# A change to a kernel

A Trainium2 kernel in Tile. Each change is traced through the code before it is run; then its result is given, and at the end why.

## The inputs

From the reference program:

~~~python
D_MODEL = 1024
BATCH = 1
SEQ = 512
DEPTH = 1
HEAD_DIM = 128
DN_HEADS = D_MODEL // 256
DN_WIDTH = DN_HEADS * HEAD_DIM
CONV_WIDTH = 4
CHUNK = 64
SWA_GROUPS = ((128, 1), (512, 4), (2048, 16))
N_GROUPS = 3
SWA_HEADS = D_MODEL // 256
SWA_WIDTH = SWA_HEADS * HEAD_DIM
ROPE_DIM = HEAD_DIM // 4
ROPE_THETA = 500000.0
N_BRANCHES = 2
EPS = 1e-6
NEG_INF = -1e30
IN_SIZES = (3 * DN_WIDTH, DN_WIDTH, DN_HEADS, DN_HEADS,
            N_GROUPS * SWA_WIDTH, N_GROUPS * SWA_WIDTH, N_GROUPS * SWA_WIDTH, SWA_WIDTH,
            N_BRANCHES * D_MODEL)
IN_COLS = sum(IN_SIZES)
DEPTH_2 = 2
N_MEM = 256
GRID_W = 64
Q_BLOCK = 128
NEG_INF_2 = -1e30
D_FF = 2816
MLA_HEADS = 8
MLA_Q_LORA = 256
MLA_KV_LORA = 128
MLA_NOPE = 64
MLA_ROPE = 32
MLA_QK = MLA_NOPE + MLA_ROPE
MLA_V = 64
ROPE_THETA_2 = 10000.0
SWA_HEADS_2 = 4
SWA_KV_HEADS = 2
SWA_GROUP = SWA_HEADS_2 // SWA_KV_HEADS
SWA_DH = 64
SWA_WINDOW = 128
NA_HEADS = 4
NA_DH = 64
NA_KR = 8
NA_KC = 16
MEM_HEADS = 4
def setup_inputs(seed=0):
    out = dict(first_inputs(seed))
    for name, value in second_inputs(seed + 1).items():
        if name != "x":
            out[name + "_2"] = value
    return out
def setup_inputs(seed=0):
    import zlib
    import numpy as np
    out = dict(_drawn_inputs(seed))
    spreads = {}
    factors = {'norm_w': 3.901,
     'dn_dt_bias': 8.0,
     'dn_norm_w': 5.719,
     'q_norm_w': 8.0,
     'k_norm_w': 8.0,
     'ffn1_norm_2': 4.515,
     'mla_q_norm_2': 6.844,
     'mla_kv_norm_2': 3.129,
     'mla_q_gain_2': 6.515,
     'mla_k_gain_2': 6.236,
     'swa_q_gain_2': 8.0,
     'swa_k_gain_2': 8.0,
     'swa_sink_2': 6.525,
     'na_q_gain_2': 8.0,
     'na_k_gain_2': 8.0,
     'mem_norm_x_2': 8.0,
     'mem_norm_m_2': 8.0,
     'mem_q_gain_2': 8.0,
     'mem_k_gain_2': 8.0,
     'ffn2_norm_2': 7.004}
    for name, (base, spread) in spreads.items():
        noise = np.random.default_rng([zlib.crc32(name.encode()), seed]).standard_normal(out[name].shape)
        drawn = base * np.exp(spread * noise) if base else spread * noise
        out[name] = __import__('jax').numpy.asarray(drawn.astype(out[name].dtype))
    for name, factor in factors.items():
        out[name] = (out[name] * factor).astype(out[name].dtype)
    return out
~~~

## The kernel

This version passes the check below. Parts that the changes do not touch are left out, as marked.

~~~python
from contextlib import ExitStack
import numpy as np
import concourse.bass as bass
import concourse.tile as tile
from concourse import mybir
F32 = mybir.dt.float32
F32R = mybir.dt.float32r
BF16 = mybir.dt.bfloat16
AF = mybir.ActivationFunctionType
OP = mybir.AluOpType
AX = mybir.AxisListType
T = 512
D = 1024
KD = D // 128
# ... lines 15 to 17 left out
HFF = NFF // 2
EPS = 1e-6
NEG = -1e30
CH = 2176
# ... lines 22 to 26 left out
def _chunks(w, width):
    return np.stack([_ktile(w[:, i:i + width]) for i in range(0, w.shape[1], width)])
class Packer:
    def __init__(self):
        self.parts, self.at, self.n = [], {}, 0
    def add(self, name, a):
        a = np.asarray(a, np.float32).reshape(128, -1)
        self.at[name] = (self.n, a.shape[1])
# ... lines 35 to 37 left out
        return np.ascontiguousarray(np.concatenate(self.parts, axis=1))
# ... lines 39 to 51 left out
    parts = []
# ... lines 53 to 65 left out
    same = (a[:, None] // 64) == (a[None, :] // 64)
    parts = [np.where(same & (a[:, None] <= a[None, :]), 0.0, NEG)]
# ... lines 68 to 95 left out
def prep(I):
    I = {k: np.asarray(v) for k, v in I.items()}
    A = {}
# ... lines 99 to 105 left out
    for l in range(L2):
# ... lines 107 to 110 left out
        for n, d in (("mla", 64), ("swa", 64), ("na", 64), ("mem", 64)):
            for s in "qk":
# ... lines 113 to 117 left out
                else:
                    c = np.concatenate([g, g])
                p.add(f"{n}{s}g{l}", c[:, None])
        p.add(f"sink{l}", _rows(I["swa_sink_2"][l]))
    A["cst"] = p.array()
    P0 = p
    t = I["conv_w"][0][:, 0, :]
    p = Packer()
    p.add("conv", t.T.reshape(12, 128, 4).transpose(1, 0, 2))
    p.add("alog", _rows(np.tile(I["dn_a_log"][0], 4)))
    p.add("dt", _rows(np.tile(I["dn_dt_bias"][0], 4)))
    p.add("dng", _rows(I["dn_norm_w"][0]))
    p.add("qg", _rows(I["q_norm_w"][0].reshape(-1)))
    p.add("kg", _rows(I["k_norm_w"][0].reshape(-1)))
    a = np.arange(128)
    same = (a[:, None] // 64) == (a[None, :] // 64)
# ... lines 134 to 138 left out
    cc = np.concatenate([c, c], 1).reshape(128, 4, 32)
    ss = np.concatenate([-s, s], 1).reshape(128, 4, 32)
    p.add("cos", cc)
    p.add("sin", ss)
# ... lines 143 to 147 left out
    p.add("cos", np.concatenate([c, c], 1).reshape(4, 128, 32).transpose(1, 0, 2))
    p.add("sin", np.concatenate([-s, s], 1).reshape(4, 128, 32).transpose(1, 0, 2))
    A["c2"] = p.array()
    P2 = p
    w = I["w_in"][0]
    ba = np.zeros((D, 128), np.float32)
    ba[:, :8] = w[:, 2048:2056]
    A["w_ba"] = _ktile(ba)
    A["w_qkv"] = _chunks(w[:, :1536], 256)
    A["w_dnz"] = _chunks(w[:, 1536:2048], 256)
    o = 2056
    sw = w[:, o:o + 4608].reshape(D, 3, 3, 4, 128).transpose(0, 3, 1, 2, 4).reshape(D, 4608)
    A["w_swa"] = _chunks(sw, 256)
    o += 4608
    A["w_swz"] = _chunks(w[:, o:o + 512], 256)
    o += 512
    A["w_gate"] = _chunks(w[:, o:o + 2048], 256)
    A["w_bdn"] = _chunks(I["w_branch_dn"][0], 512)
    A["w_bsw"] = _chunks(I["w_branch_swa"][0], 512)
    A["w_out"] = _chunks(I["w_out"][0], 256)
    for l in range(L2):
        for n in ("ffn1", "ffn2"):
            w = I[f"{n}_w_in_2"][l]
            w = np.concatenate([w[:, :FF].reshape(D, NFF, 128), w[:, FF:].reshape(D, NFF, 128)], axis=2).reshape(D, -1)
            A[f"{n}_a{l}"] = _chunks(w, 256)
            w = I[f"{n}_w_out_2"][l]
            A[f"{n}_b{l}"] = np.concatenate([_chunks(w[:FF // 2], 128), _chunks(w[FF // 2:], 128)])
        w = I["w_mix_in_2"][l]
        A[f"mixq{l}"] = _ktile(w[:, :256])
        A[f"mixkv{l}"] = _ktile(w[:, 256:384])
        sq = w[:, 416:672].reshape(D, 4, 64)[:, [0, 2, 1, 3]].reshape(D, 256)
        za = np.concatenate([w[:, 384:416], sq, w[:, 672:928]], axis=1)
        A[f"mixA{l}"] = _chunks(za, 272)
        A[f"mixN{l}"] = _chunks(w[:, 928:], 256)
        w = I["mla_w_uq_2"][l]
        A[f"uq{l}"] = np.stack([_ktile(w[:, :384]), _ktile(w[:, 384:])])
        A[f"ukv{l}"] = I["mla_w_ukv_2"][l].reshape(128, 2, 4, 2, 64).transpose(1, 0, 3, 2, 4).reshape(2, 128, 512)
        w = I["w_mix_out_2"][l]
# ... lines 186 to 193 stand in the diff
    return A, (P0.at, P1.at, P2.at)
class Prog:
    def __init__(self, ctx, tc, A, at, O):
        self.tc, self.nc, self.A, self.at, self.O = tc, tc.nc, A, at, O
        P = lambda n, b, **k: ctx.enter_context(tc.tile_pool(name=n, bufs=b, **k))
        self.p_c = P("c", 1)
        self.p_w = P("w", 4)
        self.p_x = P("x", 4)
        self.p_h = P("h", 9)
        self.p_r = P("r", 1)
        self.p_b = P("b", 9)
        self.p_s = P("s", 4)
        self.ctx = ctx
        self.scope = None
        PS = bass.MemoryType.PSUM
        self.q_acc = P("acc", 3, space=PS)
        self.q_s = P("ss", 2, space=PS)
        self.q_t = P("st", 3, space=PS)
        self.due, self.clock, self.bg = [], 0, []
        self.room(768, raw=3, k=1, p=3, pt=2)
    def room(self, width, **pools):
        if self.scope:
            self.scope.close()
        self.scope = self.ctx.enter_context(ExitStack())
        self.width = width
        for name, bufs in pools.items():
            setattr(self, f"p_{name}", self.scope.enter_context(self.tc.tile_pool(name=f"{name}{width}", bufs=bufs)))
    def start(self):
        self.cst = self.const("cst", self.at[0])
        self.ident = self.c("ident")
        self.ones = self.c("ones")
        self.half = self.p_c.tile([128, 1], F32, name="half")
        self.nc.vector.memset(self.half, -0.5)
    def later(self, n, fn, *a):
        self.due.append((self.clock + n, len(self.due), fn, a))
    def tick(self, steps=1):
        self.clock += 1
        while True:
            run = [d for d in self.due if d[0] <= self.clock]
            if not run:
                break
            d = min(run, key=lambda d: d[0])
            self.due.remove(d)
            d[2](*d[3])
        for _ in range(steps):
            self.step()
    def step(self):
        while self.bg:
            try:
                next(self.bg[0])
                return True
            except StopIteration:
                self.bg.pop(0)
        return False
    def flush(self):
        while self.due:
            self.tick(0)
        while self.step():
            pass
    def const(self, name, at, pool=None):
        n = self.A[name].shape[1]
        t = (pool or self.p_c).tile([128, n], F32, name=name, tag=name)
        self.nc.sync.dma_start(t, self.A[name])
        return t, at
    def c(self, name, src=None):
        t, at = src or self.cst
        o, n = at[name]
        return t[:, o:o + n]
    def b(self, dt=F32):
        return self.p_b.tile([128, 512], dt, name="b", tag="b")
    def p(self):
        return self.p_p.tile([128, self.width], F32, name="p", tag="p")
    def pt(self, dt=F32):
        return self.p_pt.tile([128, self.width], dt, name="pt", tag="pt")
    def x4(self, dt=F32R):
        return self.p_x.tile([128, 4, 512], dt, name="x", tag="x")
    def h(self, dt=F32):
        return self.p_h.tile([128, 4, 512], dt, name="h", tag="h")
    def acc(self):
        return self.q_acc.tile([128, 512], F32, name="acc", tag="acc")
    def ss(self):
        return self.q_s.tile([128, 512], F32, name="ss", tag="ss")
    def st(self):
        return self.q_t.tile([128, 512], F32, name="st", tag="st")
# ... lines 278 to 284 stand in the diff
        per = k if k * c <= CH // 2 else -(-k // 2)
# ... lines 286 to 293 stand in the diff
                s = slice(i * m // parts, (i + 1) * m // parts)
                nc.scalar.activation(h[:, s], r[:, s], AF.Copy)
                low.tensor_tensor(l[:, s], r[:, s], h[:, s].bitcast(F32), op=OP.subtract)
            hi += [h[:, o:o + c] for o in range(0, m, c)]
            lo += [l[:, o:o + c] for o in range(0, m, c)]
        return hi, lo
    def split(self, src, hi, lo, scale=None):
        nc = self.nc
        if scale is None:
            nc.scalar.activation(hi, src, AF.Copy)
            nc.vector.tensor_tensor(lo, src, hi.bitcast(F32), op=OP.subtract)
        else:
            nc.scalar.activation(hi, src, AF.Copy, scale=scale)
            nc.vector.scalar_tensor_tensor(lo, src, scale, hi.bitcast(F32), op0=OP.mult, op1=OP.subtract)
    def gemm_f(self, ps, wh, wl, c0, c1, x, first=True, last=True):
        mm = self.nc.tensor.matmul
        n = len(x)
        for k, (xh, xl) in enumerate(x):
            a, b = wh[k][:, c0:c1], wl[k][:, c0:c1]
            mm(ps, a, xh, start=first and k == 0, stop=False)
            mm(ps, a, xl, start=False, stop=False)
            mm(ps, b, xh, start=False, stop=last and k == n - 1)
    def gemm_f2(self, pa, pb, wh, wl, c0, x, late=1):
        mm = self.nc.tensor.matmul
        n = len(x)
        for ks in (range(n - late), range(n - late, n)):
            for ps, c in ((pa, c0), (pb, c0 + 128)):
                for k in ks:
                    a, b = wh[k][:, c:c + 128], wl[k][:, c:c + 128]
                    mm(ps, a, x[k][0], start=k == 0, stop=False, skip_group_check=True)
                    mm(ps, a, x[k][1], start=False, stop=False, skip_group_check=True)
                    mm(ps, b, x[k][0], start=False, stop=k == n - 1, skip_group_check=True)
    def gemm_t(self, ps, x, sel, wh, wl, c0, c1, ks=None):
        mm = self.nc.tensor.matmul
        n = len(x)
        part = dict(skip_group_check=True) if ks else {}
        for k in ks or range(n):
            a, b = sel(x[k][0]), sel(x[k][1])
            mm(ps, a, wh[k][:, c0:c1], start=k == 0, stop=False, **part)
            mm(ps, a, wl[k][:, c0:c1], start=False, stop=False, **part)
            mm(ps, b, wh[k][:, c0:c1], start=False, stop=k == n - 1, **part)
    def turn(self, ps, src, n=4):
        for i in range(n):
            self.nc.tensor.transpose(ps[:, i * 128:(i + 1) * 128], src(i), self.ident)
    def rsqrt(self, out, ms, scale, eps=EPS):
        n = ms.shape[1]
        self.nc.vector.tensor_scalar(out, ms, scale, eps, op0=OP.mult, op1=OP.add)
        self.nc.gpsimd.tensor_tensor(out, out, self.half.to_broadcast([128, n]), op=OP.pow)
    def norm_split(self, xt, gain, out=None, n=T, parts_first=False):
        return Norm(self, xt, gain, out, n, parts_first)
    def col_sums(self, acc, sels):
        ps = self.st()
        for i, s in enumerate(sels):
            self.nc.tensor.matmul(ps[:, i:i + 1], s(acc), self.ones[:, 0:1], start=True, stop=True)
        return ps[:, :len(sels)]
    def row_ps(self, cols):
        ps = self.ss()
        for i in range(4):
            self.nc.tensor.matmul(ps[:, i * 128:(i + 1) * 128], cols[:, i:i + 1].to_broadcast([128, 128]),
                                  self.ident, start=True, stop=True)
        return ps
    def row(self, cols, R=None):
        ps = self.row_ps(cols)
        if R is None:
            R = self.p_r.tile([128, 512], F32, name="R", tag="R")
        self.nc.scalar.activation(R, ps, AF.Copy)
        return R
    def piped(self, items, lag=2):
        n = len(items)
        for i in range(n + lag + 1):
            for stage, j in ((1, i - lag), (0, i), (2, i - lag - 1)):
                if 0 <= j < n:
                    items[j][stage]()
            yield
    def pipe(self, items, lag=2, steps=1):
        for _ in self.piped(items, lag):
            self.tick(steps)
class Norm:
    def __init__(self, g, xt, gain, out=None, n=T, parts_first=False):
        self.g, self.acc, self.parts, self.n = g, None, [], n
        for k in range(KD):
            if out is None and k % 4 == 0:
                hi, lo = g.x4(), g.x4()
            xh, xl = out[k] if out else (hi[:, k % 4], lo[:, k % 4])
# ... lines 378 to 385 left out
    def add(self, acc, x, scale, engine=None):
        g, nc = self.g, self.g.nc
        sq = g.b()[:, :self.n]
# ... lines 389 to 394 left out
        (engine or nc.gpsimd).tensor_tensor(acc, acc, sq, op=OP.add)
        return acc
    def cols(self, extra=()):
        if self._rc is None:
            g = self.g
            sels = [nat(i) for i in range(self.n // 128)] + list(extra)
            self._rc = g.p_s.tile([128, 8], F32, name="rc", tag="rc", bufs=3)[:, :len(sels)]
            g.rsqrt(self._rc, g.col_sums(self.acc, sels), 1.0 / D)
        return self._rc
# ... lines 404 to 407 left out
def nat(i):
    return lambda t: t[:, i * 128:(i + 1) * 128]
# ... lines 410 to 413 left out
def bc(col, n):
    return col[:, :, None].to_broadcast([128, col.shape[1], n])
def tview(xt):
    return lambda k: xt[k // 4][:, k % 4]
def hs(h):
    return slice(h * 128, (h + 1) * 128)
def v3(t):
    return t.rearrange("p (h i) -> p h i", h=4)
def first_block(g):
    nc, A = g.nc, g.A
    xt = [g.h(), g.h()]
    X = tview(xt)
# ... lines 426 to 430 left out
    norm = g.norm_split(X, g.c("norm_w"), parts_first=True)
# ... lines 432 to 434 left out
    C = lambda n: g.c(n, c1)
# ... lines 436 to 450 left out
    def rates():
        rc = norm.cols([mod4(i) for i in range(4)])
        R = norm.row()
# ... lines 454 to 457 left out
        ps = g.st()
# ... lines 459 to 469 left out
        nc.scalar.activation(cv(T2), cv(T2), AF.Ln, bias=1.0)
# ... lines 471 to 473 left out
        ps = g.st()
# ... lines 475 to 479 left out
    qkv, sums = {}, {}
    def conv_tile(ps, which, h):
# ... lines 482 to 491 left out
        if which < 2:
            sq = g.b()
# ... lines 494 to 508 left out
    S = {}
# ... lines 510 to 544 left out
        ps = g.ss()
# ... lines 546 to 552 left out
        ps = g.ss()
# ... lines 554 to 578 left out
    for n, which in enumerate((0, 1, 2)):
        qkv[which] = g.h()
        for half in range(2):
            wh, wl = nw if n == 0 and half == 0 else g.chunk3(A["w_qkv"][which * 2 + half], 8, 1, nc.gpsimd)
# ... lines 583 to 591 left out
    rc, R = norm.cols(), norm.row()
# ... lines 593 to 600 left out
        ps = g.st()
        g.turn(ps, lambda h: N[:, hs(h)])
        nc.vector.tensor_tensor(v3(Ts[p]), v3(ps), CB("M1"), op=OP.mult)
        nc.vector.tensor_tensor(v3(Ts[p]), v3(Ts[p]), idb, op=OP.add)
        nc.gpsimd.tensor_tensor(v3(Us[p]), v3(N), CB("M1T"), op=OP.mult)
        nc.gpsimd.tensor_tensor(v3(Us[p]), v3(Us[p]), idb, op=OP.add)
# ... lines 607 to 615 left out
        ps = packed(g.ss(), b)
# ... lines 617 to 619 left out
    def inv_tu(p, b):
        X = Xs.pop(p)
# ... lines 622 to 648 left out
    for _ in inverse():
# ... lines 650 to 654 left out
        ps = g.ss()
# ... lines 656 to 661 left out
    def scan():
        St = None
        for p in range(4):
# ... lines 665 to 670 left out
            for c in range(2):
# ... lines 672 to 674 left out
                first, last = p == 0 and c == 0, p == 3 and c == 1
# ... lines 676 to 687 left out
                if not last:
                    pss = g.ss()
# ... lines 690 to 697 left out
                    nc.tensor.matmul(pso[r, hs(h)], S["at"][r, p, hc(h)], vn[r, hs(h)], start=first and h == 0, stop=True, skip_group_check=True)
                yield
            sq = g.b()
# ... lines 701 to 713 left out
        ps = g.st()
# ... lines 715 to 717 left out
    for half in range(2):
        wh, wl = g.chunk3(A["w_dnz"][half], 8)
        for p in range(4):
# ... lines 721 to 724 left out
            zv = z.rearrange("p (h d) -> p h d", h=2)
# ... lines 726 to 731 left out
    for half in range(2):
        wh, wl = g.chunk3(A["w_swz"][half], 8)
# ... lines 734 to 748 left out
    R = g.row(rc[:, 4:8])
    swT = g.h()
    def attn_first(hd, q4, k4, v4):
# ... lines 752 to 754 left out
        for r in range(4):
# ... lines 756 to 759 left out
            P = g.p()
# ... lines 761 to 780 left out
    gain = {0: C("qg").rearrange("p (g d) -> p g d", g=3), 1: C("kg").rearrange("p (g d) -> p g d", g=3)}
# ... lines 782 to 807 left out
    def place(ys, blocks, qk):
        for j in qk:
            hd, i = blocks[j]
            ps = g.st()
            g.turn(ps, lambda r: ys[r // 2].rearrange("p (r b d) -> p r b d", r=2, b=2)[:, r % 2, j])
            nc.scalar.activation(heads[hd][i // 3][:, i % 3], ps, AF.Copy)
    for ci in range(18):
        wh, wl = g.chunk3(A["w_swa"][ci], 8)
# ... lines 816 to 819 left out
        qk = [j for j in range(2) if blocks[j][1] < 6]
# ... lines 821 to 838 left out
    parts = {}
    def branch(i, src):
        hi, lo = g.h(F32R), g.h(F32R)
        for k in range(4):
            g.split(src[:, k], hi[:, k], lo[:, k])
        parts[i] = [(hi[:, k], lo[:, k]) for k in range(4)]
    sig = []
    for m in range(8):
        wh, wl = g.chunk3(A["w_gate"][m], 8)
# ... lines 848 to 863 left out
    for half in range(2):
        wd = g.chunk3(A["w_bdn"][half], 4)
        ws = g.chunk3(A["w_bsw"][half], 4)
        for j in range(4):
# ... lines 868 to 875 left out
            if j == 0:
                hi, lo = g.x4(), g.x4()
            mh, ml = hi[:, j], lo[:, j]
            g.split(a, mh, ml)
            merged.append((mh, ml))
    xt = [g.h(), g.h()]
    X = tview(xt)
    for k in range(KD):
        nc.sync.dma_start(X(k), A["x"][k])
    for m in range(4):
        wh, wl = g.chunk3(A["w_out"][m], 8)
        pa, pb = g.acc(), g.acc()
        g.gemm_f2(pa, pb, wh, wl, 0, merged, 2 if m == 0 else 1)
        for j, ps in enumerate((pa, pb)):
            xk = X(2 * m + j).rearrange("p (l r) -> p l r", r=4)
            nc.vector.tensor_tensor(xk, xk, ps.rearrange("p (r l) -> p l r", r=4), op=OP.add)
    return xt
def ffn(g, name, l, xt, x, row, done=None):
    nc, A = g.nc, g.A
    X = tview(xt)
    wa, wb = A[f"{name}_a{l}"], A[f"{name}_b{l}"]
    for half in range(2):
        hh, hl = [g.h(F32R) for _ in range(3)], [g.h(F32R) for _ in range(3)]
        hv = [(hh[f // 4][:, f % 4], hl[f // 4][:, f % 4]) for f in range(HFF)]
        for f in range(HFF):
            wh, wl = g.chunk3(wa[half * HFF + f], 8)
            pg, pu = g.acc(), g.ss()
            g.gemm_f2(pg, pu, wh, wl, 0, x) if half == 0 and f == 0 else (
                g.gemm_f(pg, wh, wl, 0, 128, x), g.gemm_f(pu, wh, wl, 128, 256, x))
            R = row()
# ... lines 906 to 910 left out
            g.split(t, *hv[f])
            g.tick()
        for d in range(KD):
            wh, wl = g.chunk3(wb[half * KD + d], HFF)
            cuts = (0, 256, T) if done and half and d == KD - 1 else (0, T)
            for c in map(slice, cuts, cuts[1:]):
                ps = g.ss()[:, c]
                g.gemm_f(ps, wh, wl, 0, 128, [(a[:, c], b[:, c]) for a, b in hv])
                nc.vector.scalar_tensor_tensor(X(d)[:, c], ps, 0.5, X(d)[:, c], op0=OP.mult, op1=OP.add)
                if done and half:
                    done(d, c)
            g.tick()
class Attn:
    def __init__(self, g, nh, d, qT, kT, v, o, window=None, bias=None, sink=None, done=None, by_head=False, per=1, order=None):
        self.g, self.nh, self.d, self.qT, self.kT, self.v, self.o = g, nh, d, qT, kT, v, o
        self.window, self.bias, self.sink, self.done, self.by_head = window, bias, sink, done, by_head
        self.st, self.per, self.step = {}, per, nh // per
        self.order = order
    def items(self):
        if self.order:
            st = lambda f, *a: (lambda: f(*a))
            o = self.order
            return [(st(self.scores2, i, o[j], o[j + 1]) if j % 2 == 0 else (lambda: None), st(self.turn, i, h), st(self.values, i, h))
                    for i in range(4) for j, h in enumerate(o)]
        order = [(h, i) for h in range(self.nh) for i in range(4)] if self.by_head else [(i, h) for i in range(4) for h in range(self.nh // self.per)]
        return [tuple((lambda f, a=a, b=b: (lambda: f(a, b)))(f) for f in (self.scores, self.turn, self.values)) for a, b in order]
    def tile_head(self, a, b):
        return (b, a) if self.by_head else (a, b)
    def scores(self, a, b):
        g, nc = self.g, self.g.nc
        i, h = self.tile_head(a, b)
        n_in = 4 if self.by_head else self.nh
        lo, hi = self.window(i)
        n = hi - lo
        if b == 0:
# ... lines 946 to 973 stand in the diff
        lo, hi = self.window(i)
        w = (hi - lo) * 128
        if h0 == self.order[0]:
            self.st[i] = g.small(32)
            self.bt = self.bias(i)
        m, n_in = self.st[i], self.nh
        ss = [g.ss()[:, :w] for h in (h0, h1)]
        qk = [(self.qT(h, i), [t[:, lo * 128:hi * 128] for t in self.kT(h)]) for h in (h0, h1)]
        for a, b in ((0, 0), (0, 1), (1, 0)):
            for s, (q, k) in zip(ss, qk):
                nc.tensor.matmul(s, q[a], k[b], start=a + b == 0, stop=a == 1)
        for s, h in zip(ss, (h0, h1)):
            P = g.p()
            mx, l = m[:, h:h + 1], m[:, n_in + h:n_in + h + 1]
            nc.vector.tensor_tensor_reduce(P[:, :w], s, self.bt(h, lo, hi), -1.0,
                                           self.sink[:, h:h + 1] if self.sink is not None else 3e38, OP.add, OP.min, mx)
            nc.scalar.activation(P[:, :w], P[:, :w], AF.Exp, scale=-1.0, bias=mx, accum_out=l)
            self.st[i, h] = P
    def turn(self, a, b):
        g, nc = self.g, self.g.nc
        i, h = self.tile_head(a, b)
        lo, hi = self.window(i)
        n = (hi - lo) * self.per
        P = self.st.pop((a, b))
        t = g.st()
        g.turn(t, lambda k: P[:, hs(k)], n)
        PT = g.pt()
        if self.per > 1:
            nc.vector.tensor_copy(PT[:, :n * 128], t[:, :n * 128])
        else:
            nc.scalar.activation(PT[:, :n * 128], t[:, :n * 128], AF.Copy)
        self.st[a, b] = PT
    def values(self, a, b):
# ... lines 1007 to 1009 left out
        lo, hi = self.window(i)
        PT = self.st.pop((a, b))
# ... lines 1012 to 1014 left out
        for j in range(self.per):
            c, hj = (b + j * self.step) * d, h + j * self.step
            for k in range(n):
                nc.tensor.matmul(self.pso[:, c:c + d], PT[:, hs(j * n + k)], self.v(lo + k, hj), start=k == 0, stop=k == n - 1)
        if b < n_in // self.per - 1:
            return
        m = self.st.pop(a)
        l = m[:, n_in:2 * n_in]
        r = m[:, 2 * n_in:3 * n_in]
        if self.sink is not None:
            nc.vector.tensor_tensor(r, m[:, :n_in], self.sink, op=OP.subtract)
            nc.scalar.activation(r, r, AF.Exp)
# ... lines 1027 to 1030 left out
        nc.vector.tensor_tensor(o if self.by_head else hv(o), hv(self.pso[:, :n_in * d]), bc(r, d), op=OP.mult)
        if self.done:
            self.done(a)
class Latent:
    def __init__(self, g, q, k, v):
        self.g, self.q, self.k, self.v, self.st = g, q, k, v, {}
        self.acc, self.o = None, None
    def items(self):
        return [tuple((lambda f=f, h=h, n=n: f(h, n)) for f in (self.scores, self.turn, self.values)) for h in range(8) for n in range(4)]
    def scores(self, h, i):
        g, nc = self.g, self.g.nc
        if (h % 2, i) == (0, 0):
            self.st["m", h // 2] = g.small(16)
        m, n = self.st["m", h // 2], 2 * i + h % 2
        mx, l = m[:, n:n + 1], m[:, 8 + n:9 + n]
        s = g.ss()
        nc.tensor.matmul(v3(s), self.q[h // 4][:96, i, hs(h % 4)], self.k[h // 4][:96, :, hs(h % 4)], start=True, stop=True)
        P = g.p()
        nc.vector.tensor_reduce(mx, s, axis=AX.X, op=OP.max, negate=True)
        self.last = nc.scalar.activation(P, s, AF.Exp, bias=mx, accum_out=l)
        self.st[h, i] = P
# ... lines 1052 to 1058 left out
        hi, lo = g.pt(F32R), g.pt(F32R)
        g.split(t, hi, lo)
        self.st["t", h, n] = hi, lo
    def values(self, h, n):
# ... lines 1063 to 1066 left out
        ps = self.ps[:, i * 256:i * 256 + 256]
        P = self.st.pop(("t", h, n))
# ... lines 1069 to 1080 left out
        if h % 2:
# ... lines 1082 to 1088 left out
            sq = g.b()
# ... lines 1090 to 1094 left out
    def out(self, gain):
        g, nc = self.g, self.g.nc
        rc = g.small(4)
        g.rsqrt(rc, g.col_sums(self.acc, [nat(i) for i in range(4)]), 1.0 / 512)
        ps = g.row_ps(rc)
        hi, lo, parts = g.h(F32R), g.h(F32R), []
        for k in range(4):
            o = self.o[:, k]
            nc.vector.tensor_tensor(o, o, ps, op=OP.mult)
            parts.append((hi[:, k], lo[:, k]))
            g.split(o, *parts[-1], gain[:, k:k + 1])
        return parts
def near(i):
    return max(i - 1, 0), min(i + 2, 4)
def head_norm(g, z, nh, d):
    nc = g.nc
    sq = g.b()[:, :nh * d]
    zv, sv = z.rearrange("p (h d) -> p h d", h=nh), sq.rearrange("p (h d) -> p h d", h=nh)
    m = g.small(2 * nh)
    nc.scalar.activation(sq, z, AF.Square)
    nc.vector.reduce_sum(m[:, :nh], sv, axis=AX.X)
    g.rsqrt(m[:, nh:2 * nh], m[:, :nh], 1.0 / d)
    nc.vector.tensor_tensor(zv, zv, bc(m[:, nh:2 * nh], d), op=OP.mult)
# ... lines 1118 to 1121 left out
def rope_tables(g, c2, l, s, tab):
    gain = g.c(f"mla{s}r{l}")
# ... lines 1124 to 1138 left out
class MemKV:
    def __init__(self, g, l):
        nc, A = g.nc, g.A
        self.g, self.l = g, l
        hl = g.x4(), g.h(F32R)
        part = lambda t, k: t[:, k // 2, (k % 2) * 256:(k % 2) * 256 + 256]
        def X(k):
            if k % 2 == 0:
                self.raw = g.b()
                nc.sync.dma_start(self.raw, A["mem"][:, k * 256:(k + 2) * 256])
            return self.raw[:, (k % 2) * 256:(k % 2) * 256 + 256]
        views = {}
        self.norm = g.norm_split(lambda k: views.setdefault(k, X(k)) if k not in views else views[k], g.c(f"mem_norm_m{l}"),
                                 out=[(part(hl[0], k), part(hl[1], k)) for k in range(KD)], n=256)
        self.k, self.v = g.b(), g.b()
    def project(self, kv):
        g, nc, z = self.g, self.g.nc, self.v if kv else self.k
        wh, wl = g.chunk3(g.A[f"memkv{self.l}"][kv], 8)
# ... lines 1157 to 1166 left out
        ps = g.st()
        g.turn(ps, lambda n: self.k[:, (n % 2) * 256 + (n // 2) * 128:(n % 2) * 256 + (n // 2) * 128 + 128])
        self.kT = g.b(F32R), g.b(F32R)
        g.split(ps, *self.kT)
def mixer(g, l, xt, c2):
    nc, A = g.nc, g.A
    X = tview(xt)
    norm = g.norm_split(X, g.c(f"mix_norm{l}"))
# ... lines 1175 to 1179 left out
    def latent(k, ps, gain):
        sq = g.b()
# ... lines 1182 to 1184 left out
    wh, wl = g.chunk3(A[f"mixq{l}"], 8)
    pa, pb = g.acc(), g.acc()
    g.gemm_f2(pa, pb, wh, wl, 0, x)
    gain = g.c(f"mlaq{l}")
# ... lines 1189 to 1191 left out
    wh, wl = g.chunk3(A[f"mixkv{l}"], 8)
    ps = g.acc()
    g.gemm_f(ps, wh, wl, 0, 128, x)
    latent(2, ps, g.c(f"mlakv{l}"))
    rc = g.p_s.tile([128, 8], F32, name="rc", tag="rc", bufs=3)
    ps = g.st()
# ... lines 1198 to 1202 left out
        ps = g.st()
# ... lines 1204 to 1216 left out
    zs = g.h()
    nw = g.chunk3(A[f"mixA{l}"][0], 8)
    for c in range(2):
        wh, wl = nw
# ... lines 1221 to 1234 left out
    def turned(z, c, hi, lo, gain=None):
        ps = g.st()
# ... lines 1237 to 1243 left out
    gain = g.c(f"grp_out_gain{l}")
    parts, turns = {}, []
    def group(name, o, i, k0):
        m, sq = g.small(2), g.b()
# ... lines 1248 to 1254 left out
    def group_turn(name, o, i, k0):
# ... lines 1256 to 1258 left out
        ps = g.st()
        g.turn(ps, lambda c: o[:, i, hs(c)], 2)
        for k in range(2):
            y, hl = ps[:, hs(k)], parts[name][k]
            if name == "na":
                y = y.rearrange("p (c r) -> p c r", r=8)
                hl = [t.rearrange("p (r c) -> p c r", r=8)[:, 16 * i:16 * i + 16] for t in hl]
            else:
                hl = [t[:, hs(i)] for t in hl]
            g.split(y, *hl, gain[:, k0 + k:k0 + k + 1])
    half = lambda t, hb: t[hb * 64:hb * 64 + 64]
# ... lines 1270 to 1284 left out
        ps = g.st()
# ... lines 1286 to 1305 left out
        ps = g.st()
# ... lines 1307 to 1314 left out
    ks = g.small(4)
    uw = {}
    def queries(hh, i):
        if i == 0:
            mq[hh] = g.x4(F32) if hh else g.h()
            uw["q"] = g.chunk3(A[f"uq{l}"][hh], 2)
        wq, q = uw["q"], mq[hh]
        y = g.b()[:, :384]
        ps = g.acc()
        g.gemm_t(ps[:, :384], cq, nat(i), *wq, 0, 384)
        nc.scalar.activation(y, ps[:, :384], AF.Copy, scale=fc[:, i:i + 1])
        head_norm(g, y, 4, 96)
        rope(g, h4(y)[:, :, 64:], tq, i, 4)
        g.later(3, heads_out, y, q, i, True)
    def keys(hh, i):
# ... lines 1330 to 1338 left out
        ps = g.acc()
# ... lines 1340 to 1342 left out
        kv = h4(y)
        ps = g.acc()
        g.gemm_t(ps[:, :256], ckv, nat(i), *wkv, 0, 256)
        nc.scalar.activation(kv[:, :, :64], h4(ps[:, :256]), AF.Copy, scale=fc[:, 4 + i:5 + i])
        sq, m = g.b()[:, :256], g.small(8)
# ... lines 1348 to 1351 left out
        nc.vector.tensor_tensor(kv[:, :, :64], kv[:, :, :64], bc(m[:, 4:8], 64), op=OP.mult)
        nc.vector.tensor_tensor(kv[:, :, 64:], kk[:, i:i + 1].to_broadcast([128, 4, 32]), bc(m[:, 4:8], 32), op=OP.mult)
        g.later(3, heads_out, y, k, i, False)
    def mla_prep(items):
        for f, hh, i in items:
            f(hh, i)
            yield
    g.bg.append(mla_prep([(queries, 0, i) for i in range(4)]))
    for c in range(3):
        wh, wl = nw
        for j in range(2):
            if c < 2 and j == 1:
                nw = g.chunk3(A[f"mixN{l}"][c + 1], 8)
            ps = g.acc()
            g.gemm_f(ps, wh, wl, j * 128, j * 128 + 128, x)
            y = g.b()
            nc.scalar.activation(y.rearrange("p (c r) -> p c r", r=8), by_col(ps), AF.Copy)
            g.later(2, na_tile, c, j, y)
            if c == 1 and j == 0:
                g.bg.append(g.piped(swa.items()))
            g.tick(5)
    def out_proj(name):
        w, x = A[f"mixo_{name}{l}"], parts[name]
        n = 8 // len(x)
        for m in range(KD // n):
            wh, wl = g.chunk3(w[m], len(x))
            for j in range(n):
                ps, d = g.ss(), n * m + j
                g.gemm_f(ps, wh, wl, j * 128, j * 128 + 128, x)
                nc.vector.tensor_tensor(X(d), X(d), ps, op=OP.add)
                yield
    def na_bias(j):
        lo, hi = near(j)
# ... lines 1385 to 1388 left out
    g.bg.append(mla_prep([(f, hh, i) for f, hh in ((keys, 0), (queries, 1), (keys, 1)) for i in range(4)]))
    g.bg.append(out_proj("swa"))
    nq, nk = g.h(F32R), g.x4()
    gn = gain_col(g, "na", l, 0.125)
    g.tick()
    for c in range(2):
        f = turned if c == 0 else lambda *a: g.later(1, turned, *a)
        f(zn, c, nq[:, c], nq[:, 2 + c], gn)
        f(zn, 2 + c, nk[:, c], nk[:, 2 + c])
    na = Attn(g, 4, 64, lambda h, i: tuple(half(nq[:, c + h // 2, hs(i)], h % 2) for c in (0, 2)),
              lambda h: [half(nk[:, c + h // 2], h % 2) for c in (0, 2)],
              lambda t, h: znv[:, t, h * 64:(h + 1) * 64], lambda j: zn[:, j, :256],
              near, na_bias, None, lambda i: g.later(1, group, "na", zn, i, 6), order=(0, 1, 2, 3))
    g.pipe(na.items())
    while g.step():
        pass
    def rest():
        yield
        split_values(1)
        for n, t in enumerate(turns):
            g.later(1 + n, group_turn, *t)
        for _ in range(20):
            yield
        yield from out_proj("na")
    split_values(0)
    g.bg.append(rest())
    mla = Latent(g, mq, mkk, mv)
    for n, _ in enumerate(g.piped(mla.items(), 3)):
        g.tick()
        if n == 20:
            with g.tc.issue_after(mla.last.ins):
                mem = MemKV(g, l)
    parts["mla"] = mla.out(gain)
# ... lines 1422 to 1483 stand in the diff
def last_norm(g, xt, gain):
    nc = g.nc
    X = tview(xt)
    sums = []
    def done(d, c):
        sq = g.b()
        nc.scalar.activation(sq[:, c], X(d)[:, c], AF.Square)
        if d < KD - 1:
            nc.scalar.activation(X(d), X(d), AF.Copy, scale=gain[:, d:d + 1])
            if sums:
                nc.gpsimd.tensor_tensor(sums[0], sums[0], sq, op=OP.add)
            else:
                sums.append(sq)
            return
        nc.vector.tensor_scalar(X(d)[:, c], X(d)[:, c], gain[:, d:d + 1], None, op0=OP.mult)
        tiles = range(c.start // 128, c.stop // 128)
        ps, rc = g.st(), g.small(2)
        for n, i in enumerate(tiles):
            for t in (sums[0], sq):
                nc.tensor.matmul(ps[:, n:n + 1], t[:, hs(i)], g.ones[:, 0:1], start=t is sums[0], stop=t is sq)
        g.rsqrt(rc, ps[:, :2], 1.0 / D)
        ps, R = g.ss()[:, c], g.b()[:, c]
        for n in range(2):
            nc.tensor.matmul(ps[:, hs(n)], rc[:, n:n + 1].to_broadcast([128, 128]), g.ident, start=True, stop=True)
        nc.scalar.activation(R, ps, AF.Copy)
        for j in range(2):
            for k in range(3):
                nc.vector.tensor_tensor(X(4 * j + k)[:, c], X(4 * j + k)[:, c], ps, op=OP.mult)
            nc.gpsimd.tensor_tensor(X(4 * j + 3)[:, c], X(4 * j + 3)[:, c], R, op=OP.mult)
            nc.sync.dma_start(g.O["out"][4 * j:4 * j + 4, :, c].rearrange("k p t -> p k t"), xt[j][:, :, c])
    return done
def second_block(g, xt):
    nc = g.nc
    X = tview(xt)
    g.room(512, raw=2, k=1, p=5, pt=4)
    c2 = g.const("c2", g.at[2], g.p_k)
    norm = g.norm_split(X, g.c("ffn1_norm0"))
# ... lines 1521 to 1528 stand in the diff
        if l + 1 < L2:
            gg = g.p_s.tile([128, 8], F32, name="gg", tag="gg", bufs=1)
            nc.vector.tensor_tensor(gg, gb, g.c(f"ffn1_norm{l + 1}"), op=OP.mult)
            norm = g.norm_split(X, gg)
            acc2 = None
            for k in range(KD):
                acc2 = norm.add(acc2, X(k), gb[:, k:k + 1])
            x, state = norm.parts, {}
            def row(norm=norm, acc2=acc2, gb=gb, state=state):
                if not state:
                    rc = norm.cols()
                    t = g.small(8)
                    nc.vector.tensor_tensor(t[:, :4], rc, rc, op=OP.mult)
                    nc.vector.tensor_tensor(t[:, :4], t[:, :4], g.col_sums(acc2, [nat(i) for i in range(4)]), op=OP.mult)
                    g.rsqrt(t[:, 4:8], t[:, :4], 1.0 / D)
                    nc.vector.tensor_tensor(t[:, 4:8], t[:, 4:8], rc, op=OP.mult)
                    state["R"] = g.row(t[:, 4:8])
                    ps = g.row_ps(rc)
                    for k in range(KD):
                        nc.vector.scalar_tensor_tensor(X(k), X(k), gb[:, k:k + 1], ps, op0=OP.mult, op1=OP.mult)
                return state["R"]
def body(tc, A, at, O):
    with ExitStack() as ctx:
        g = Prog(ctx, tc, A, at, O)
        second_block(g, first_block(g))
def kernel(**inputs):
    import concourse.bacc as bacc
    from concourse.bass_utils import run_bass_kernel_spmd
    arrays, at = prep(inputs)
    arrays = {f"in_{k}": v for k, v in arrays.items()}
    nc = bacc.Bacc("TRN2", target_bir_lowering=False, num_devices=1)
    A = {k[3:]: nc.dram_tensor(k, v.shape, mybir.dt.from_np(v.dtype), kind="ExternalInput").ap() for k, v in arrays.items()}
    O = {"out": nc.dram_tensor("out_0", (KD, 128, T), F32, kind="ExternalOutput").ap()}
    with tile.TileContext(nc, schedule_with_timeline_sim=True) as tc:
        body(tc, A, at, O)
    r = run_bass_kernel_spmd(nc, [arrays], core_ids=[0])
    y = np.asarray(r.results[0]["out_0"]).reshape(D, T)
    return np.ascontiguousarray(y.T)[None]
~~~

## The check

Each version is built for the chip and then run in the instruction-level simulator with its race detector on. The run must end, and the outputs must be finite and agree with the reference within bounds. A version can fail by a data race, a semaphore race, a deadlock, NaN or inf, wrong values, a read of memory that it has not written, or a refusal by the build. The simulator fills memory that was never written with NaN and refuses most reads of bytes that still belong to an earlier tile. Tile gives a tile its slot at its first write; tiles of one tag take their slots in the order in which the code first writes them, while other ready work may be reordered; a deadlock over slots is found when the kernel is built. The race detector takes semaphore waits and drains, with what follows from them, as order. Queue order serves between TensorE's matmuls and transposes, except in the row-tile case below; on another engine it does not order a compute instruction's write after an earlier compute instruction's read, whatever the distance. It also counts as data races, when nothing orders them, two engines on one PSUM bank and 32-partition quadrant, reads included; two matmuls from different row tiles of one tiling mode into one bank and quadrant; and two Pool instructions in which different Q7 cores both read or both write the same 16 partitions, the cores being counted from each operand's start partition. A wait on an engine's compute instruction covers its earlier compute instructions. Most reads of SBUF or PSUM bytes last written under another tensor's name are refused, padding included.

## Change 1, to the kernel above

~~~diff
--- before.py
+++ after.py
@@ -186,8 +186,10 @@
         A[f"mixo_mla{l}"] = _chunks(w[:512], 256)
         A[f"mixo_swa{l}"] = _chunks(w[512:768], 512)
         A[f"mixo_na{l}"] = _chunks(w[768:], 512)
-        A[f"memq{l}"] = _chunks(I["mem_w_q_2"][l], 256)
-        A[f"memkv{l}"] = _chunks(I["mem_w_kv_2"][l], 256)
+        order = lambda w: w.reshape(D, 4, 64)[:, [0, 2, 1, 3]].reshape(D, 256)
+        A[f"memq{l}"] = _chunks(order(I["mem_w_q_2"][l]), 256)
+        w = I["mem_w_kv_2"][l]
+        A[f"memkv{l}"] = _chunks(np.concatenate([order(w[:, :256]), w[:, 256:]], axis=1), 256)
         A[f"memo{l}"] = _ktile(I["mem_w_o_2"][l])
         A[f"nab{l}"] = _bias_na(I["na_rel_bias_2"][l])
     A = {k: np.ascontiguousarray(v, np.float32) for k, v in A.items()}
@@ -278,7 +280,7 @@
     def small(self, n=32):
         assert n <= 32
         return self.p_s.tile([128, 32], F32, name="s", tag="s", bufs=17)[:, :n]
-    def chunk3(self, ap, k, parts=1, low=None):
+    def chunk3(self, ap, k, parts=1, low=None, into=None):
         nc = self.nc
         low = low or nc.vector
         c = ap.shape[1] // k
@@ -286,8 +288,11 @@
         hi, lo = [], []
         for k0 in range(0, k, per):
             m = min(per, k - k0) * c
-            h = self.p_w.tile([128, CH // 2], F32R, name="wh", tag="wh")
-            l = self.p_w.tile([128, CH // 2], F32R, name="wl", tag="wl")
+            if into:
+                h, l = (t.rearrange("p a b -> p (a b)")[:, k0 * c:k0 * c + m] for t in into)
+            else:
+                h = self.p_w.tile([128, CH // 2], F32R, name="wh", tag="wh")
+                l = self.p_w.tile([128, CH // 2], F32R, name="wl", tag="wl")
             r = self.p_raw.tile([128, CH // 2], F32, name="raw", tag="raw")
             nc.sync.dma_start(r[:, :m], ap[:, k0 * c:k0 * c + m])
             for i in range(parts):
@@ -946,28 +951,21 @@
             self.st[a] = g.small(32)
             self.bt = self.bias(i) if self.bias else None
         m, w, per = self.st[a], n * 128, self.per
-        s = g.ss()[:, :per * w]
-        for j in range(per):
-            sj = s[:, j * w:(j + 1) * w]
-            q, k = self.qT(h + j * self.step, i), self.kT(h + j * self.step)
-            if isinstance(q, tuple):
-                k = [t[:, lo * 128:hi * 128] for t in k]
-                nc.tensor.matmul(sj, q[0], k[0], start=True, stop=False)
-                nc.tensor.matmul(sj, q[0], k[1], start=False, stop=False)
-                nc.tensor.matmul(sj, q[1], k[0], start=False, stop=True)
-            else:
-                nc.tensor.matmul(v3(sj), q, k[:, lo:hi], start=True, stop=True)
+        ss = [g.ss()[:, :w] for j in range(per)]
+        qk = [(self.qT(h + j * self.step, i), self.kT(h + j * self.step)) for j in range(per)]
+        for qi, ki in ((0, 0), (0, 1), (1, 0)):
+            for s, (q, k) in zip(ss, qk):
+                nc.tensor.matmul(s, q[qi], k[ki][:, lo * 128:hi * 128], start=qi + ki == 0, stop=qi == 1)
         P = g.p()
         mx, l = (m[:, o + b:o + b + (per - 1) * self.step + 1:self.step] for o in (0, n_in))
         if self.bt:
-            nc.vector.tensor_tensor_reduce(P[:, :w], s, self.bt(h, lo, hi), -1.0,
+            nc.vector.tensor_tensor_reduce(P[:, :w], ss[0], self.bt(h, lo, hi), -1.0,
                                            self.sink[:, h:h + 1] if self.sink is not None else 3e38, OP.add, OP.min, mx)
             nc.scalar.activation(P[:, :w], P[:, :w], AF.Exp, scale=-1.0, bias=mx, accum_out=l)
         else:
-            nc.vector.tensor_reduce(mx, s.rearrange("p (j k) -> p j k", j=per) if per > 1 else s, axis=AX.X, op=OP.max, negate=True)
-            for j in range(per):
-                c = slice(j * w, (j + 1) * w)
-                nc.scalar.activation(P[:, c], s[:, c], AF.Exp, bias=mx[:, j:j + 1], accum_out=l[:, j:j + 1])
+            for j, s in enumerate(ss):
+                nc.vector.tensor_reduce(mx[:, j:j + 1], s, axis=AX.X, op=OP.max, negate=True)
+                nc.scalar.activation(P[:, j * w:(j + 1) * w], s, AF.Exp, bias=mx[:, j:j + 1], accum_out=l[:, j:j + 1])
         self.st[a, b] = P
     def scores2(self, i, h0, h1):
         g, nc = self.g, self.g.nc
@@ -1422,62 +1420,116 @@
     mem.project(0)
     mem.project(1)
     g.flush()
-    for _ in out_proj("mla"):
-        pass
-    return mem
-def memory(g, l, xt, mem):
+    return mem, parts["mla"]
+def memory(g, l, xt, mem, mla):
     nc, A = g.nc, g.A
     X = tview(xt)
-    norm = g.norm_split(X, g.c(f"mem_norm_x{l}"))
-    wh, wl = g.chunk3(A[f"memq{l}"][0], 8)
-    qT = g.h(F32R)
+    gain = g.c(f"mem_norm_x{l}")
+    wo = [g.chunk3(A[f"mixo_mla{l}"][m], 4) for m in range(4)]
+    hh = [slice(0, 256), slice(256, 512)]
+    wq = g.h(F32R), g.h(F32R)
+    wqh, wql = g.chunk3(A[f"memq{l}"][0], 8, into=wq)
+    xh, xl = [g.x4(), g.x4()], [g.x4(), g.x4()]
+    x = [(xh[k // 4][:, k % 4], xl[k // 4][:, k % 4]) for k in range(KD)]
+    qT, o, hl = g.h(F32R), g.h(), g.h(F32R)
     gq = gain_col(g, "mem", l, 0.125)
-    def place(i, z):
-        ps = g.st()
+    acc = [None, None]
+    rcs = [g.p_s.tile([128, 8], F32, name="rc", tag="rc", bufs=3) for _ in range(2)]
+    def residual(hf, d):
+        c = hh[hf]
+        ps = (g.acc if hf else g.ss)()[:, c]
+        g.gemm_f(ps, *wo[d // 2], d % 2 * 128, d % 2 * 128 + 128, [(a[:, c], b[:, c]) for a, b in mla])
+        nc.vector.tensor_tensor(X(d)[:, c], X(d)[:, c], ps, op=OP.add)
+        g.split(X(d)[:, c], x[d][0][:, c], x[d][1][:, c], gain[:, d:d + 1])
+        sq = g.b()[:, :256]
+        nc.scalar.activation(sq, X(d)[:, c], AF.Square)
+        if acc[hf] is None:
+            acc[hf] = sq
+        else:
+            nc.gpsimd.tensor_tensor(acc[hf], acc[hf], sq, op=OP.add)
+    zs = {}
+    def products(i, ks):
+        if ks[0] == 0:
+            zs[i] = g.acc()
+        g.gemm_t(zs[i][:, :256], x, nat(i), wqh, wql, 0, 256, ks)
+    def queries(hf):
+        rc = rcs[hf]
+        g.rsqrt(rc[:, 0:2], g.col_sums(acc[hf], [nat(0), nat(1)]), 1.0 / D)
+        nc.vector.tensor_tensor(rc[:, 2:4], rc[:, 0:2], rc[:, 0:2], op=OP.mult)
+        m = g.small(16)
+        for n in range(2):
+            i = 2 * hf + n
+            z, sq = g.b()[:, :256], g.b()[:, :256]
+            nc.scalar.activation(sq, zs[i][:, :256], AF.Square)
+            nc.scalar.activation(z, zs[i][:, :256], AF.Copy)
+            zs[i] = z
+            nc.vector.reduce_sum(m[:, 4 * n:4 * n + 4], sq.rearrange("p (h d) -> p h d", h=4), axis=AX.X)
+            nc.vector.tensor_scalar(m[:, 4 * n:4 * n + 4], m[:, 4 * n:4 * n + 4], rc[:, 2 + n:3 + n], None, op0=OP.mult)
+        g.rsqrt(m[:, 8:16], m[:, 0:8], 1.0 / 64)
+        for n in range(2):
+            zv = zs[2 * hf + n].rearrange("p (h d) -> p h d", h=4)
+            f = m[:, 8 + 4 * n:12 + 4 * n]
+            nc.vector.tensor_scalar(f, f, rc[:, n:n + 1], None, op0=OP.mult)
+            nc.vector.tensor_tensor(zv, zv, bc(f, 64), op=OP.mult)
+    def place(i):
+        z, ps = zs.pop(i), g.st()
         g.turn(ps, lambda hp: z[:, hs(hp)], 2)
         g.split(ps[:, :256].rearrange("p (k t) -> p k t", k=2), qT[:, :2, hs(i)], qT[:, 2:, hs(i)], gq)
-    def query(i, ps):
-        z = g.b()[:, :256]
-        nc.scalar.activation(z, ps[:, :256], AF.Copy, scale=norm.cols()[:, i:i + 1])
-        head_norm(g, z, 4, 64)
-        g.later(2, place, i, z)
-    pss = [g.acc() for i in range(3)]
-    for ks in (range(6), range(6, KD)):
-        for i in range(3):
-            g.gemm_t(pss[i][:, :256], norm.parts, nat(i), wh, wl, 0, 256, ks)
-            if ks[-1] == KD - 1:
-                query(i, pss[i])
-                g.tick()
     half = lambda t, hb: t[hb * 64:hb * 64 + 64]
-    o = g.h()
-    hi, lo = g.h(F32R), g.h(F32R)
     w = {}
     def turned(i):
         ps = g.st()
         g.turn(ps, lambda c: o[:, i, hs(c)], 2)
-        kv = ps[:, :256].rearrange("p (k t) -> p k t", k=2)
-        g.split(kv, hi[:, 0:2, hs(i)], lo[:, 0:2, hs(i)])
-        if i == 1:
-            g.bg.append(out(0))
+        g.split(ps[:, :256].rearrange("p (k t) -> p k t", k=2), hl[:, 0:2, hs(i)], hl[:, 2:4, hs(i)])
     def out(hf):
-        if not w:
-            w["o"] = g.chunk3(A[f"memo{l}"], 2)
-        c = slice(hf * 256, hf * 256 + 256)
-        parts = [(hi[:, k, c], lo[:, k, c]) for k in range(2)]
+        c = hh[hf]
         for k in range(KD):
+            if not w:
+                w["o"] = g.chunk3(A[f"memo{l}"], 2)
             ps = g.acc()[:, :256]
-            g.gemm_f(ps, *w["o"], k * 128, k * 128 + 128, parts)
+            g.gemm_f(ps, *w["o"], k * 128, k * 128 + 128, [(hl[:, n, c], hl[:, 2 + n, c]) for n in range(2)])
             nc.vector.tensor_tensor(X(k)[:, c], X(k)[:, c], ps, op=OP.add)
             yield
-    at = Attn(g, 4, 64, lambda h, i: tuple(half(qT[:, c + h // 2, hs(i)], h % 2) for c in (0, 2)),
-              lambda h: [half(t[:, (h // 2) * 256:(h // 2) * 256 + 256], h % 2) for t in mem.kT],
+    at = Attn(g, 4, 64, lambda h, i: tuple(half(qT[:, c + h % 2, hs(i)], h // 2) for c in (0, 2)),
+              lambda h: [half(t[:, (h % 2) * 256:(h % 2) * 256 + 256], h // 2) for t in mem.kT],
               lambda t, h: mem.v[:, t * 256 + h * 64:t * 256 + h * 64 + 64], lambda i: o[:, i, :256],
               lambda i: (0, 2), None, None, lambda i: g.later(1, turned, i), per=2)
-    ps = g.ss()
-    g.gemm_t(ps[:, :256], norm.parts, nat(3), wh, wl, 0, 256)
-    query(3, ps)
-    g.tick()
-    g.pipe(at.items(), steps=2)
+    items = at.items()
+    first, second = g.piped(items[:4]), g.piped(items[4:])
+    def step(it):
+        next(it, None)
+        g.tick(0)
+    for d in range(KD):
+        residual(0, d)
+    for d in range(2):
+        residual(1, d)
+    for i in (0, 1):
+        products(i, range(KD))
+    queries(0)
+    for d in (2, 3):
+        residual(1, d)
+    for n, d in enumerate(range(4, KD)):
+        if n < 2:
+            place(n)
+        residual(1, d)
+        if n >= 1:
+            step(first)
+    for ks in (range(6), range(6, KD)):
+        for i in (2, 3):
+            products(i, ks)
+            step(first)
+    queries(1)
+    o0 = out(0)
+    for n in range(4):
+        step(first)
+        if n:
+            next(o0, None)
+    for i in (2, 3):
+        place(i)
+        next(o0, None)
+    for n in range(7):
+        step(second)
+        next(o0, None)
     g.flush()
     for _ in out(1):
         pass
@@ -1521,8 +1573,7 @@
     x, row = norm.parts, norm.row
     for l in range(L2):
         ffn(g, "ffn1", l, xt, x, row)
-        mem = mixer(g, l, xt, c2)
-        memory(g, l, xt, mem)
+        memory(g, l, xt, *mixer(g, l, xt, c2))
         norm = g.norm_split(X, g.c(f"ffn2_norm{l}"))
         ffn(g, "ffn2", l, xt, norm.parts, norm.row, None if l + 1 < L2 else last_norm(g, xt, g.c(f"block_norm{l}")))
         gb = g.c(f"block_norm{l}")
~~~

### Trace

1. Hunks in order.
- prep: `memq` columns and the first 256 `memkv` columns get 64-wide heads reordered [0,2,1,3]; V columns stay.
- `chunk3`: `into=` sends hi/lo to two given tiles instead of tags wh/wl.
- `scores`: one `ss` bank per head of the pair, matmuls interleaved over heads, the non-tuple branch gone, one reduce per head.
- `mixer`: no longer projects "mla"; returns `mem, parts["mla"]`.
- `memory`: rewritten. It folds in the mla projection by token halves, holds wh/wl ×4, x ×4, h ×7, rc ×2, and interleaves attention by hand.
- `second_block`: passes the pair on.

2. Head order. After `order`, z columns 0:64, 64:128, 128:192, 192:256 are heads 0, 2, 1, 3. `turn` on `hs(0)` puts h0 on partitions 0-63 and h2 on 64-127 of block 0; block 1 has h1 and h3. The query reads `qT[:, c + h % 2, hs(i)], h // 2`: h=2 gives block 0, upper half, which is right. In `kT`, turn n takes token block n%2 and column pair n//2, so pair 0 fills columns 0:256 and pair 1 fills 256:512. The read `(h % 2) * 256`, half `h // 2` agrees. V is read at `h * 64` in natural order, and `c = (b + j * self.step) * d` writes natural order for `memo`. The gain column is `[g, g]`, alike for every head. Closed.

3. `chunk3(A[f"memq{l}"][0], 8, into=wq)`: the row is 2048 wide, c=256, and 2048 > 1088 gives per=4. The trips k0=0 and k0=4 have m=1024 and take flat columns 0:1024 and 1024:2048 of a [128,4,512] tile, which has exactly 2048. `hi += [h[:, o:o + c] ...]` gives 8 slices. `raw` holds 1088, enough. All 2048 columns are written before `gemm_t` reads them.

4. `scores` with per=2: w=256 and `ss` takes both slots of its tag. The order is (0,0) for j=0 and 1, then (0,1), then (1,0); start is at sum 0 and stop at qi=1, so each bank has its own group. Heads b and b+2 now sit on partitions 0-63 and 64-127, which are different row tiles. Do two row tiles meet in one bank? The Trainium skill's PSUM page warns that different row tiles may not access one bank at the same time. Here j=0 and j=1 have separate tiles, hence separate banks. A slot is reused only after the DVE reduce and ACT Exp of the former tile. Closed.

5. Does holding both `ss` slots starve anything? `pso` is allocated in lines left out. `scores2` already takes two `ss` tiles while the same class carries `pso` across heads, in the build that passes. `residual(0, d)` takes one `ss`, ends with its reads, and all eight precede the first score. Closed.

6. `swa`: its constructor is left out, so whether it reaches `scores`, and whether `qT` returns a tuple, is not printed. The bias arm reads `ss[0]` of width w, the former width at per=1. `turned(z, c, hi, lo, gain)` makes hi/lo pairs, consistent with tuples. Nothing printed contradicts it.

7. `residual`: `mixo_mla` has 4 chunks, [128,1024] each, k=4, one tile each, so `wo` holds all 4 wh and 4 wl slots. Does another chunk need one before the last use, `residual(1, 7)`? memq goes into h tiles. `memo` (2048 wide, c=1024, per=1, two tiles) is first written in `out(0)`, after the residuals. No cycle. Weight columns `d // 2`, `d % 2 * 128` match the removed `out_proj` with n=2. The add, the gain split and the square cover columns c only, and each half's readers use only those columns.

8. h slots: xt 2, mla hi/lo 2, wq 2, qT, o, hl make 9 of 9. Other mixer tiles have their last reads before this function, `mla.o` in `Latent.out` included. ffn2's tiles come after the last reads here. Exactly full, no overrun. x: xh 2 and xl 2 make 4 of 4; the memory norm's x tile is last read in `project`.

9. b slots: `mem.v` and two kT make 3; acc[0], acc[1] make 5; two z make 7; two remain for sq. In `queries(0)` sq0, z0, sq1, z1 are written in turn, each sq dying at its reduce. acc[0] dies at `col_sums` as well. 9 suffices. rc: two of three.

10. PSUM `acc`, 3 slots, taking the worst case that `pso` lives there. `residual(1,0)` and `(1,1)` pass through; zs[0] and zs[1] are freed by `queries(0)`. Later zs[2] is written, a step writes pso for i=0, then zs[3]: three. The next step ends values for i=0 and frees pso; the next pso takes that slot. `out(0)` starts after `queries(1)` has read zs[2], zs[3]. No cycle.

11. Schedule by hand. `first` has 4 items and lag 2, so 7 effective steps. Steps 1-3 fall in residual d=5,6,7; step 1 scores item (0,0) after `place(0)`, and step 3 scores (1,0) after `place(1)`. Steps 4-7 fall in the products loop. Step 5 ends values for i=0: `later(1, turned, 0)` comes due in the same `tick(0)`. Step 7 does so for i=1. `next(it, None)` makes the four further calls harmless. `o0` first runs after that, so hl tokens 0-255 are written. Its nexts number 3+2+7=12, against 8 blocks, so it completes. `second` scores i=2 after both places; its seventh step and tick run `turned(3)`, then `out(1)` covers 256:512.

12. `products`: i=0,1 use `range(KD)`, after all `residual(0, *)`. i=2,3 use range(6) then range(6,8); d=0..7 of half 1 are finished before, since d runs 0-1, 2-3, 4-7. `start=k == 0` occurs once per bank, and the interrupted zs[2] group shares its bank with nothing, so its written-bits stand.

13. `queries` arithmetic: x carries X times gain without the row factor. m = sum(raw²)·rc², rsqrt at 1/64 with EPS, then f times rc scales raw z. This equals the old copy scaled by rc and then head-normed. rc[:, 0:4] and m[:, 0:16] are written before they are read. The pow runs on GpSimd over SBUF operands only; the PSUM sums are read by VectorE. Each VectorE instruction has at most one PSUM tensor input. The Pool adds start at partition 0 in all operands.

14. Removed block: `out_proj("mla")` had run after `g.flush()`, and `residual` takes its place with every d and both halves, so no update of X is lost. The ffn2 norm still follows the last `out(1)`.

15. Weighing: no fault was reached. The riskiest new access is the pair of row-tile scores, closed by `ss = [g.ss()[:, :w] for j in range(per)]`, which gives each its own bank. Next is the exact fill of h and wh/wl, closed by memq going into h tiles and by `memo` being loaded only after the residuals. What remains is the unseen `swa` constructor. A pass is expected.

Verdict before the run: it passes the check (chance of passing: 88 in 100).

### Result

The version passed the check. It also gave the right result on a Trainium2 chip.

## Why change 1 passed

A near version failed with a data race:

~~~text
PsumBankConflict: PSUM bank conflict (core 0): PE WRITE(ss_12151) and the earlier PE WRITE(ss_12151) both use PSUM bank 3, partitions 0-31, and nothing orders them: the earlier instruction is PE instruction #7246 and engine PE is only synchronized with PE instructions through #7237. PSUM collision: two Tensor Engine matmuls from different row tiles (stationary operands at SBUF partitions 0 and 64, tiling mode 64x128) write the same PSUM bank quadrant (partitions 0-127 and 0-127) without ordering. The PE array runs different row tiles of one tiling mode concurrently; on trn2 this is NRT error 1004 (PSUM_COLLISION) at 4 or more fp32 columns per matmul and silently wrong sums at 1-2 columns.
[cut]
~~~

From that version to this one:

~~~diff
--- before.py
+++ after.py
@@ -952,21 +952,19 @@
             self.bt = self.bias(i) if self.bias else None
         m, w, per = self.st[a], n * 128, self.per
-        s = g.ss()[:, :per * w]
+        ss = [g.ss()[:, :w] for j in range(per)]
+        qk = [(self.qT(h + j * self.step, i), self.kT(h + j * self.step)) for j in range(per)]
         for qi, ki in ((0, 0), (0, 1), (1, 0)):
-            for j in range(per):
-                q, k = self.qT(h + j * self.step, i), self.kT(h + j * self.step)
-                nc.tensor.matmul(s[:, j * w:(j + 1) * w], q[qi], k[ki][:, lo * 128:hi * 128], start=qi + ki == 0, stop=qi == 1,
-                                 skip_group_check=per > 1)
+            for s, (q, k) in zip(ss, qk):
+                nc.tensor.matmul(s, q[qi], k[ki][:, lo * 128:hi * 128], start=qi + ki == 0, stop=qi == 1)
         P = g.p()
         mx, l = (m[:, o + b:o + b + (per - 1) * self.step + 1:self.step] for o in (0, n_in))
         if self.bt:
-            nc.vector.tensor_tensor_reduce(P[:, :w], s, self.bt(h, lo, hi), -1.0,
+            nc.vector.tensor_tensor_reduce(P[:, :w], ss[0], self.bt(h, lo, hi), -1.0,
                                            self.sink[:, h:h + 1] if self.sink is not None else 3e38, OP.add, OP.min, mx)
             nc.scalar.activation(P[:, :w], P[:, :w], AF.Exp, scale=-1.0, bias=mx, accum_out=l)
         else:
-            nc.vector.tensor_reduce(mx, s.rearrange("p (j k) -> p j k", j=per) if per > 1 else s, axis=AX.X, op=OP.max, negate=True)
-            for j in range(per):
-                c = slice(j * w, (j + 1) * w)
-                nc.scalar.activation(P[:, c], s[:, c], AF.Exp, bias=mx[:, j:j + 1], accum_out=l[:, j:j + 1])
+            for j, s in enumerate(ss):
+                nc.vector.tensor_reduce(mx[:, j:j + 1], s, axis=AX.X, op=OP.max, negate=True)
+                nc.scalar.activation(P[:, j * w:(j + 1) * w], s, AF.Exp, bias=mx[:, j:j + 1], accum_out=l[:, j:j + 1])
         self.st[a, b] = P
     def scores2(self, i, h0, h1):
~~~

The easiest place to break is the pair of score products. `order` makes the head columns [0, 2, 1, 3], and `qT` is read at half `h // 2`. With per=2 and step 2, heads b and b+2 therefore sit on partitions 0-63 and 64-127: two row tiles, now interleaved by `zip(ss, qk)`.

What keeps it right is `ss = [g.ss()[:, :w] for j in range(per)]`. Two live PSUM tiles never share a bank, so each head has its own, and a slot returns only after its reduce and Exp.

The near version wrote both heads into one tile, at `s[:, j * w:(j + 1) * w]`. Its message names PE writes to one tile, `ss_12151`, in bank 3, with stationary operands at partitions 0 and 64 in mode 64x128, and nothing ordering them. Disjoint columns and `skip_group_check` do not help. The deciding rule is in the message and in the Trainium skill's PSUM page: different row tiles may not write one bank and quadrant at once.

The kernel before the change also put both heads in one bank. It was protected by its old selection, `half(qT[:, c + h // 2, hs(i)], h % 2)`: heads b and b+2 have the same `h % 2`, hence one row tile, where TensorE queue order serves. The near version on a chip: not run.

The trace in hindsight. The forecast was right. Step 4 decided it: it named the two row tiles and closed on separate `ss` tiles, which is the point the near run confirms. Recounted: 2+2+2+3 = 9 h slots, 3+2+7 = 12 calls against 8 blocks, seven steps per piped half. Step 6 rested on the left-out `swa` constructor, and step 10 on an assumed place for `pso`; the pass shows that neither breaks this build. The fit of the h and wh/wl slots is settled likewise.

To carry over. When heads are reordered so that paired matmuls of one tiling mode contract on different partition halves, check that the two no longer share a PSUM bank and quadrant, unless a wait or an explicit drain orders them: there, queue order that served one row tile does not serve two.
